# A change to a kernel

A Trainium2 kernel in Tile. Each change is traced through the code before it is run; then its result is given, and at the end why.

## The inputs

From the reference program:

~~~python
D_MODEL = 1024
BATCH = 1
SEQ = 1024
DEPTH = 1
MEM_LEN = 256
CHUNK = 128
SG_GROUPS = 8
SG_GROUP_DIM = 64
SG_WIDTH = SG_GROUPS * SG_GROUP_DIM
MLA_HEADS = 8
MLA_NOPE = 64
MLA_ROPE = 32
MLA_V = 64
MLA_QK = MLA_NOPE + MLA_ROPE
MLA_Q_RANK = 384
MLA_KV_RANK = 256
MLA_WIDTH = MLA_HEADS * MLA_V
MEM_HEADS = 4
MEM_HEAD_DIM = 128
MEM_WIDTH = MEM_HEADS * MEM_HEAD_DIM
N_BRANCH = 3
D_FF = 2816
ROPE_BASE = 10000.0
EPS = 1e-6
Q_BLOCK = 128
NEG = -1e30
COL_U = 0
COL_V = COL_U + SG_WIDTH
COL_CQ = COL_V + SG_WIDTH
COL_CKV = COL_CQ + MLA_Q_RANK
COL_KR = COL_CKV + MLA_KV_RANK
COL_QM = COL_KR + MLA_ROPE
COL_GATE = COL_QM + MEM_WIDTH
IN_COLS = COL_GATE + N_BRANCH * D_MODEL
kernel_name = "hybrid_gated_sgu_mla_memxattn_macaron"
_drawn_inputs = setup_inputs
def setup_inputs(seed: int = 0) -> dict:
    key = jax.random.key(seed)
    ks = iter(jax.random.split(key, 40))
    def nrm(shape, scale):
        return jax.random.normal(next(ks), shape, jnp.float32) * scale
    def gain(n):
        return 1.0 + nrm((DEPTH, n), 0.05)
    L = DEPTH
    d = D_MODEL
    x = nrm((BATCH, SEQ, d), 1.0)
    mem = nrm((BATCH, MEM_LEN, d), 1.0)
    offset = jax.random.randint(next(ks), (BATCH, 1), 0, 1024, dtype=jnp.int32)
    positions = offset + jnp.arange(SEQ, dtype=jnp.int32)[None, :]
    return {
        "x": x,
        "mem": mem,
        "positions": positions,
        "ffn1_norm": gain(d),
        "ffn1_w_gu": nrm((L, d, 2 * D_FF), d ** -0.5),
        "ffn1_w_down": nrm((L, D_FF, d), D_FF ** -0.5),
        "mix_norm": gain(d),
        "w_in": nrm((L, d, IN_COLS), d ** -0.5),
        "b_gate": nrm((L, N_BRANCH * d), 0.02),
        "sg_ln_g": gain(SG_WIDTH),
        "sg_ln_b": nrm((L, SG_WIDTH), 0.02),
        "sg_w": nrm((L, SG_GROUPS, CHUNK, CHUNK), 0.5 * CHUNK ** -0.5),
        "sg_b": 1.0 + nrm((L, SG_GROUPS, CHUNK), 0.1),
        "mla_cq_norm": gain(MLA_Q_RANK),
        "mla_w_uq": nrm((L, MLA_Q_RANK, MLA_HEADS * MLA_QK), MLA_Q_RANK ** -0.5),
        "mla_ckv_norm": gain(MLA_KV_RANK),
        "mla_w_ukv": nrm((L, MLA_KV_RANK, MLA_HEADS * (MLA_NOPE + MLA_V)), MLA_KV_RANK ** -0.5),
        "mla_q_norm": gain(MLA_QK),
        "mla_k_norm": gain(MLA_QK),
        "mem_norm": gain(d),
        "mem_w_kv": nrm((L, d, 2 * MEM_WIDTH), d ** -0.5),
        "mem_q_norm": gain(MEM_HEAD_DIM),
        "mem_k_norm": gain(MEM_HEAD_DIM),
        "w_branch_a": nrm((L, SG_WIDTH, d), SG_WIDTH ** -0.5),
        "w_branch_b": nrm((L, MLA_WIDTH, d), MLA_WIDTH ** -0.5),
        "w_branch_c": nrm((L, MEM_WIDTH, d), MEM_WIDTH ** -0.5),
        "w_out": nrm((L, d, d), d ** -0.5),
        "ffn2_norm": gain(d),
        "ffn2_w_gu": nrm((L, d, 2 * D_FF), d ** -0.5),
        "ffn2_w_down": nrm((L, D_FF, d), D_FF ** -0.5),
    }
def setup_inputs(seed=0):
    import zlib
    import numpy as np
    out = dict(_drawn_inputs(seed))
    spreads = {}
    factors = {'ffn1_norm': 2.752,
     'b_gate': 8.0,
     'sg_ln_g': 53.845,
     'sg_ln_b': 200.0,
     'mla_cq_norm': 8.0,
     'mla_ckv_norm': 8.0,
     'mla_q_norm': 8.0,
     'mla_k_norm': 8.0,
     'mem_norm': 8.0,
     'mem_q_norm': 8.0,
     'mem_k_norm': 8.0,
     'ffn2_norm': 3.354,
     'sg_b': 8.0}
    for name, (base, spread) in spreads.items():
        noise = np.random.default_rng([zlib.crc32(name.encode()), seed]).standard_normal(out[name].shape)
        drawn = base * np.exp(spread * noise) if base else spread * noise
        out[name] = __import__('jax').numpy.asarray(drawn.astype(out[name].dtype))
    for name, factor in factors.items():
        out[name] = (out[name] * factor).astype(out[name].dtype)
    return out
~~~

## The kernel

This version passes the check below. Parts that the changes do not touch are left out, as marked.

~~~python
from contextlib import ExitStack, nullcontext
import concourse.bass as bass
import concourse.tile as tile
from concourse import mybir
from concourse._compat import with_exitstack
from concourse.masks import make_identity
F32 = mybir.dt.float32
F32R = mybir.dt.float32r
BF16 = mybir.dt.bfloat16
I32 = mybir.dt.int32
ACT = mybir.ActivationFunctionType
ALU = mybir.AluOpType
AXX = mybir.AxisListType.X
P = 128
D = 1024
S = 1024
DT = D // P
NT = S // P
F = 2816
FT = F // P
SGW = 512
SGG = 8
H = 8
NOPE = 64
ROPE = 32
QK = NOPE + ROPE
VD = 64
QR = 384
KVR = 256
MH = 4
MD = 128
ML = 256
# ... lines 33 to 40 left out
RW = (LW + SGW) // 2
RSQRT = 1573622528.0
class Kernel:
    def __init__(self, ctx, tc, a, out):
        self.tc, self.nc, self.a, self.out, self.last, self.hold, self.queue = tc, tc.nc, a, out, None, None, None
# ... lines 46 to 50 left out
        self.wp = pool("wp")
        self.tp = pool("tp")
        self.ps = pool("ps", 1, space=bass.MemoryType.PSUM)
        self.dram = pool("dram", 1, space=bass.MemoryType.DRAM)
    def h4(self, dt=F32):
        return self.hp.tile([P, 2, 512], dt, name="h4", tag="h", bufs=16)
    def hrows(self):
        t = [[self.h4(F32R) for _ in range(2)] for _ in range(DT // 2)]
        return [tuple(x[:, d % 2] for x in t[d // 2]) for d in range(DT)]
    def x4(self, dt=F32):
        return self.xp.tile([P, 2, 512], dt, name="x4", tag="x", bufs=10)
    def split_pair(self, room=None):
        return tuple((room or self.x4)(F32R).rearrange("p a w -> p (a w)") for _ in range(2))
    def raw(self):
        return self.wp.tile([P, D], F32, name="raw", tag="raw", bufs=3)
    def wide(self, tag):
        return self.wp.tile([P, D], F32R, name=tag, tag=tag, bufs=5)
    def row(self):
        return self.tp.tile([P, 512], F32, name="t", tag="t", bufs=6)
    def fetch(self, src, rooms=()):
        n, width = src.shape[1:]
        per, rooms = D // width, list(rooms)
        for k0 in range(0, n, per):
            m = min(per, n - k0)
            raw = rooms.pop(0)().rearrange("p a w -> p (a w)") if rooms else self.raw()
            raw = raw[:, :m * width]
            i = self.nc.sync.dma_start(raw, src[:, k0:k0 + m, :].rearrange("p k w -> p (k w)"))
            if self.queue is not None:
                self.after(i, self.queue)
            yield m, width, raw
    def load(self, src, tiles=None, **kw):
        return self.convert(self.fetch(src), tiles, **kw)
    def convert(self, fetched, tiles=None, pool=()):
        out, at = [], 0
        for m, width, raw in fetched:
            hi, lo = tiles() if tiles else (self.wide("whi"), self.wide("wlo"))
# ... lines 87 to 92 left out
    def parts(self, n):
        return [slice(i * 512 // n, (i + 1) * 512 // n) for i in range(n)]
# ... lines 95 to 98 left out
    def banks(self, name):
        return self.tc.tile_pool(name=name, bufs=1, space=bass.MemoryType.PSUM)
    def bank(self):
        return self.ps.tile([P, 512], F32, name="bank", tag="b", bufs=4)
    def split(self, hi, lo, src, eng=None):
        i = self.nc.scalar.copy(hi, src)
        if self.hold is not None:
            self.after(i, self.hold)
        return (eng or self.nc.vector).tensor_tensor(lo, src, hi.bitcast(F32), op=ALU.subtract)
# ... lines 108 to 115 left out
    def mm3(self, out, s, m, first, last, **kw):
        mmul = self.nc.tensor.matmul
        i = mmul(out, s[0], m[0], start=first, stop=False, **kw)
        mmul(out, s[0], m[1], start=False, stop=False, **kw)
        self.last = mmul(out, s[1], m[0], start=False, stop=last, **kw)
        return i
# ... lines 122 to 175 left out
        for _ in range(9):
# ... lines 177 to 186 left out
    def late_constants(self):
        nc, a, const = self.nc, self.a, self.const
        def load(name, shape):
            t = const.tile(shape, F32, name="c_" + name)
            nc.sync.dma_start(t, a[name])
            return t
# ... lines 193 to 215 left out
    def rope_tables(self, rope_g, pos_i, inv):
        nc, a, const, tc = self.nc, self.a, self.const, self.tc
        half = ROPE // 2
# ... lines 219 to 226 left out
        room = [self.row().rearrange("p (k t f) -> p k t f", k=4, t=NT) for _ in range(2)]
# ... lines 228 to 249 left out
        for key, unit in (("h", 2**22), ("m", 2**11), ("i", 1)):
            c = Fraction(unit) / (2 * pi)
            c -= round(c)
            hi = Fraction(round(c * 2**12), 2**12)
# ... lines 254 to 285 left out
    def rotate(self, eng, dst, src, tabs, shape, behind=None):
        half = ROPE // 2
# ... lines 288 to 293 left out
        rows, n = [self.row() for _ in range(2)], shape[-2] * shape[-1] * (shape[1] if nd == 4 else 1)
        dims = "p (t h f) -> p t h f" if nd == 4 else "p (t f) -> p t f"
        r = [rows[i // 2][:, i % 2 * n:(i % 2 + 1) * n].rearrange(dims, f=half, t=shape[1]) for i in range(4)]
        for y, x, c in zip(r, (x1, x2, x2, x1), (c1, s2, c2, s1)):
# ... lines 298 to 300 left out
        eng.tensor_tensor(o1, r[0], r[1], op=ALU.subtract)
        eng.tensor_tensor(o2, r[2], r[3], op=ALU.add)
    def norm_feed(self, acc, x, w, eng=None, late=False):
        sq = self.row()[:, :w]
        i = self.nc.scalar.activation(sq, x, ACT.Square)
        if late:
            self.after(i, self.last)
        if acc is None:
            return sq
        (eng or self.nc.vector).tensor_tensor(acc, acc, sq, op=ALU.add)
        return acc
    def token_sums(self, acc, late=False, bank=None, more=()):
        n = acc.shape[-1] // P
        b = (bank or self.bank)()[:, :n]
        for t in range(n):
            for m, x in enumerate((acc, *more)):
                i = self.nc.tensor.matmul(
                    b[:, t:t + 1], x[:, t * P:(t + 1) * P], self.ones, start=m == 0, stop=m == len(more))
                if late and t == m == 0:
                    self.after(i, self.last)
        self.final = i
        return b
    def turned_sums(self, acc, parts=1, late=False):
        nc, n = self.nc, acc.shape[-1] // P
        out = self.stat("ts", NT * 2)[:, :n * parts]
        for t0 in range(0, n, 4):
            m = min(4, n - t0)
            b = self.bank()
            for t in range(m):
                i = nc.tensor.transpose(b[:, t * P:(t + 1) * P], acc[:, (t0 + t) * P:(t0 + t + 1) * P], self.ident)
                if late and t0 == t == 0:
                    self.after(i, self.last)
            nc.vector.tensor_reduce(
                out[:, t0 * parts:(t0 + m) * parts],
                b[:, :m * P].rearrange("p (x d) -> p x d", d=P // parts), axis=AXX, op=ALU.add)
        self.final = i
        return out
    def norm_scale(self, r, late=False, bank=None):
        n = r.shape[-1]
        b = (bank or self.bank)()
        for t in range(n):
            i = self.nc.tensor.transpose(
                b[:, t * P:(t + 1) * P], r[:, t:t + 1].to_broadcast([P, P]), self.ident)
            if late and t == 0:
                self.after(i, self.last)
        self.final = i
        return b[:, :n * P]
    def after(self, i, first):
        self.tc.add_manual_dep(
            i.ins, first.ins.name,
            mybir.DependencyInfo(mybir.DependencyClass.NoSync, mybir.DependencyReason.DATA),
            reason="order on the engine")
    def norm_put(self, hi, lo, x, g, scale):
# ... lines 354 to 366 left out
    def qkv(self, lat, asides, p1):
        nc, a, tc = self.nc, self.a, self.tc
        half = ROPE // 2
# ... lines 370 to 373 left out
        with tc.tile_pool(name="qkvp", bufs=1) as p:
# ... lines 375 to 431 left out
    def branches(self, br, yt, sink):
# ... lines 433 to 435 left out
        def weights(d):
            if d not in w:
                self.queue = self.sig_mark
                x = self.load(a["w_branch"][br, d // 2])
                self.queue = None
                w[d // 2 * 2], w[d // 2 * 2 + 1] = x[:4], x[4:]
        weights(0)
        yield
        for n, (dt, hf) in enumerate(steps):
            for d, _ in steps[n:n + 2]:
                weights(d)
            sig = self.row()
# ... lines 448 to 452 left out
    def branch_pairs(self, br, yt, more, room, steps, sink):
        nc, a, w, t = self.nc, self.a, {}, {}
        for dt, hf in steps:
            if dt not in w:
                x = self.load(a["w_branch"][br, dt // 2])
                w[dt], w[dt + 1] = x[:4], x[4:]
            if dt not in t:
                t[dt] = [x() for x in ((self.x4, room) if room else (self.x4,) if dt % 2 == 0 else ())]
                for x, src in zip(t[dt], (self.sig[br * DT + dt], more[dt])):
                    nc.sync.dma_start(x, src)
            x = [x[:, hf] for x in t[dt]]
            for src in (self.sig[br * DT + dt], more[dt])[len(x):]:
                x.append(self.row())
                nc.sync.dma_start(x[-1], src[:, hf])
            sig, m = x
            b = self.bank()
            self.branch(b, w[dt], yt, hf)
            nc.vector.tensor_tensor(sig, sig, b, op=ALU.mult)
            nc.gpsimd.tensor_tensor(sig, sig, m, op=ALU.add)
            sink(dt, hf, t[dt][0] if room else sig)
            yield
    def branch(self, ps, wb, yt, hf):
        for j in range(4):
            self.mm3(ps, wb[j], tuple(x[:, hf * 512:hf * 512 + 512] for x in yt[j]), j == 0, j == 3)
# ... lines 477 to 495 left out
            def split(hf):
                vs[hf] = v8("v_hi", hf), v8("v_lo", hf)
                for i, v in enumerate(rows[hf]):
                    self.v_mark = self.split(*(x[:, 2 * i:2 * i + 2] for x in vs[hf]), v)
# ... lines 500 to 562 left out
        ts = [self.wide(n).bitcast(F32) for n in ("whi", "wlo")]
        for t, src in zip(ts, srcs):
# ... lines 565 to 569 left out
        nc.gpsimd.tensor_tensor(ts[0], ts[0], ts[1], op=ALU.add)
        yield ts[0]
    def rounded(self, src, dst, scaled=None):
        nc = self.nc
        hi, lo = self.wide("whi"), self.wide("wlo")
        n = src.shape[1] * src.shape[2]
        hi, lo = hi[:, :n], lo[:, :n]
# ... lines 577 to 585 left out
    def parts_of(self, src, width, room=None):
        n = src.shape[-1]
        ts = [t[:, :n] for t in (room() if room else (self.wide("whi"), self.wide("wlo")))]
# ... lines 589 to 593 left out
        jobs = [self.rounded(self.a["mem_w_kv"][g][:, 2 * c:2 * c + 2], self.wkv[g, c])
                for g in range(2) for c in range(4)]
# ... lines 596 to 607 left out
        when = {}
        for first, some in ((0, jobs), (1, small)):
# ... lines 610 to 629 left out
        v, row = self.nc.vector, self.row()
# ... lines 631 to 635 left out
        half = lambda o: slice(o * P // 2, (o + 1) * P // 2)
# ... lines 637 to 654 left out
        ts = [[self.h4(F32R) for _ in range(2)] for _ in range(2)]
        for t, src in zip(ts, self.mrows):
# ... lines 657 to 661 left out
        def product(w):
            ps = self.mm()
            for d in range(DT):
                for i in range(2):
                    s = tuple(x[d][:, i * P:(i + 1) * P] for x in mt)
                    self.mm3(ps[:, i], s, w[d], d == 0, d == DT - 1)
            return ps
        ps = product(w + self.mem_weights(0, [None], 3))
# ... lines 670 to 675 left out
        ps = product(w)
# ... lines 677 to 688 left out
        for c, room in enumerate(rooms):
# ... lines 690 to 698 left out
        for ts, src in zip(qs, self.mq):
# ... lines 700 to 764 left out
        for _ in filler:
# ... lines 766 to 772 left out
    def attention(self, products):
        nc, tc = self.nc, self.tc
        for _ in range(11):
# ... lines 776 to 788 left out
        with tc.tile_pool(name="att", bufs=1) as p:
# ... lines 790 to 835 left out
            def turn(h, j):
                prs, out = st[h, j], []
                for c in range(j + 1):
                    if c % 2 == 0:
                        hi, lo = (self.wide(n).rearrange("p (c q) -> p c q", c=2) for n in ("whi", "wlo"))
                    b = self.bank()
                    order = (2 * c + 1, 2 * c)
                    for s, kk in enumerate(order):
                        for t in range(2):
                            if kk <= 2 * j + t:
                                at = (2 * s + t) * P
# ... lines 847 to 855 left out
            def value(h, j):
# ... lines 857 to 870 left out
                if h % 2 and j % 2:
# ... lines 872 to 884 left out
                    cols = slice((j - 1) * 2 * P, (j + 1) * 2 * P)
# ... lines 886 to 908 left out
    def mixer(self, lat):
# ... lines 910 to 914 left out
        md, mc = dt([DT, P, 2, 512], "md"), dt([DT, P, 2, 512], "mc")
        def asides():
            lat.turn(1)
            self.mem_t = self.mem_rows()
            yield
            pair = lambda: self.split_pair(self.h4)
            self.mem_w = self.mem_weights(0, [pair] * 3)
            yield
        def sink_a(d, f, sig, ps):
            nc.vector.tensor_tensor(sig, sig, ps, op=ALU.mult)
            nc.sync.dma_start(md[d][:, f], sig)
        def sink_c(d, f, rows):
            if f:
                nc.sync.dma_start(mc[d], rows)
        with tc.tile_pool(name="pv", bufs=1) as self.pv:
            half = ROPE // 2
            for hf in range(2):
                t = slice(hf * 4, hf * 4 + 4)
                self.rotate(
                    nc.gpsimd, lat.krr[:, t], lat.kr[:, t], [x[:, t] for x in self.rope["k"]], [P, NT // 2, half])
            with tc.tile_pool(name="q1", bufs=1) as p1:
                last = self.qkv(lat, asides(), p1)
                with tc.tile_pool(name="sgu", bufs=1) as p:
                    yc = self.sgu(lat.v, p, sink_a, last)
# ... lines 939 to 970 stand in the diff
                self.out[c - n + 1:c + 1, :, cols].rearrange("c p t -> p c t"),
                rows.t[half, c // 2][:, c % 2 - n + 1:c % 2 + 1])
    def run(self):
        nc, tc, a = self.nc, self.tc, self.a
        x1d, x2d = (self.dram.tile([2, DT // 2, P, 2, 512], F32, name=n) for n in ("x1d", "x2d"))
        def from_input(rows, half, p):
            cols = slice(half * 512, half * 512 + 512)
            nc.sync.dma_start(
                rows.take(half, p), a["x"][2 * p:2 * p + 2, :, cols].rearrange("c p t -> p c t"))
        def keep(dst, rows, half, c):
            if c % 2:
                nc.sync.dma_start(dst[half, c // 2], rows.t[half, c // 2])
        with tc.tile_pool(name="f1", bufs=1) as fp, self.banks("f1ps") as self.pm:
            self.constants()
            g_ffn1 = self.const.tile([P, DT], F32, name="g_ffn1")
            norm = OpNorm(self, Rows(self), lambda: g_ffn1, True)
            ffn = SwiGLU(self, a["ffn1_w_gu"], a["ffn1_w_down"], fp, norm, 1)
            ffn.start(
                lambda half, p: from_input(norm.t, half, p),
                lambda: nc.scalar.dma_start(g_ffn1, a["ffn1_norm"]))
            ffn.up(4, self.weight_jobs())
            late = self.late_constants()
# ... lines 993 to 995 left out
            gates = Gates(self, a["w_gate"], fp, norm)
            def sink(half, c):
                add = norm.square(half, c, 2 if (half, c) == (1, DT - 1) else 1)
                keep(x1d, rows, half, c)
                return add
            def root():
                norm.root(0)
            def turn():
                norm.turn(0)
                scale = self.row()
                nc.scalar.copy(scale, norm.s[0])
                norm.s[0] = scale
            do = lambda f, *x: lambda: f(*x)
            sums = []
            def step(n):
                if not sums:
                    sums.append(gates.sum_steps(1))
                for _ in range(n):
                    next(sums[0], None)
            E = mybir.EngineType
            with tc.manual_schedule(engines={E.PE, E.SP, E.DVE, E.Activation}):
# ... lines 1017 to 1045 stand in the diff
                    (0, 1), (), ([(0, "a")], [(1, "a")]),
                    [lambda: None, lambda: ffn.fetch(2, [self.x4] * 2)],
                    turn=5, third=(2, None, [lambda: ffn.spill(0, ffn.w4, nc.vector)]), count=2)
            ffn.up(3)
            rows = Rows(self)
            with tc.manual_schedule(engines={E.PE, E.SP, E.DVE, E.Activation}):
                ffn.down(
                    rows, lambda half, p: nc.sync.dma_start(rows.take(half, p), x2d[half, p]),
                    lambda half, c: self.store(rows, half, c))
class Rows:
    def __init__(self, k):
        self.k, self.t = k, {}
    def take(self, half, p):
        self.t[half, p] = t = self.k.x4()
        return t
    def __call__(self, half, c):
        return self.t[half, c // 2][:, c % 2]
class OpNorm:
    def __init__(self, k, rows, gain, scaled=False):
        self.k, self.x, self.t, self.gain, self.scaled = k, rows, rows, gain, scaled
        self.acc, self.r, self.s, self.op, self.rows = {}, {}, {}, {}, {}
        self.more = []
    def feed(self, half, c, parts=1):
        self.square(half, c, parts)()
    def square(self, half, c, parts=1):
        k, acc = self.k, self.acc
        sq, x = k.row(), self.x(half, c)
        for n in k.parts(parts):
            k.nc.scalar.activation(sq[:, n], x[:, n], ACT.Square)
        def add():
            if half in acc:
                for n in k.parts(parts):
                    k.nc.vector.tensor_tensor(acc[half][:, n], acc[half][:, n], sq[:, n], op=ALU.add)
            else:
                acc[half] = sq
        def keep():
            self.more.append(sq)
        add.keep = keep
        return add
    def tokens(self, half):
        k = self.k
        more, self.more = self.more, []
        if half == 0 and not self.scaled:
            self.s[half] = k.turned_sums(self.acc.pop(half), late=True)
        else:
            self.s[half] = k.token_sums(self.acc.pop(half), late=k.last is not None, more=more)
    def root(self, half):
        self.r[half] = self.k.rms(self.s[half], 4, D)
    def sums(self, half):
        self.tokens(half)
        self.root(half)
    def turn(self, half):
        k = self.k
        self.s[half] = k.norm_scale(self.r[half], late=k.last is not None)
    def norm(self, half, p):
        t, s, v = self.t.t[half, p], self.s[half], self.k.nc.vector
        if self.scaled:
            v.tensor_tensor(t, t, s.unsqueeze(1).to_broadcast([P, 2, 512]), op=ALU.mult)
            return t
        for k in range(2):
            c = 2 * p + k
            v.scalar_tensor_tensor(
                t[:, k], in0=t[:, k], scalar=self.gain()[:, c:c + 1], in1=s, op0=ALU.mult, op1=ALU.mult)
        return t
    def put(self, name, p, src, room=None):
        self.put_later(name, p, src, room)()
    def put_later(self, name, p, src, room=None):
        k = self.k
        hi, lo = ((room or k.h4)(F32R) for _ in range(2))
        self.op.setdefault(name, {})[p] = (hi, lo)
        return k.split_later(hi, lo, src)
    def first(self):
        return [lambda: self.sums(0), lambda: self.turn(0), lambda: self.part(0), lambda: self.part(1)]
    def high(self, p):
        self.rows[p] = [self.norm(0, 2 + p)]
    def low(self, p):
        b12 = self.norm(0, p)
        self.k.nc.vector.tensor_tensor(b12, self.rows[p][0], b12, op=ALU.subtract)
        self.rows[p].append(b12)
# ... lines 1125 to 1131 left out
    def t2(self, p):
# ... lines 1133 to 1135 left out
    def t1(self, p):
# ... lines 1137 to 1139 left out
    def t4(self, p):
# ... lines 1141 to 1143 left out
class Seven:
    def __init__(self, k, w, pool, norm):
        self.k, self.nc, self.norm, self.w, self.pool = k, k.nc, norm, w, pool
        self.quad, self.made, self.mark, self.extra = {}, {}, None, []
    def w4(self, dt=F32):
        return self.pool.tile([P, 2, 512], dt, name="w4", tag="w4", bufs=11)
    def raw(self):
        return self.k.raw().rearrange("p (a w) -> p a w", a=2)
    def fetch(self, f, rooms=None):
        t = [room() for room in rooms or [self.k.x4] * 4]
        for p in range(2):
            self.nc.sync.dma_start(t[p], self.w[f][:, 2 * p:2 * p + 2])
        self.quad[f] = t
    def sums(self, f, rooms=None, order="3241"):
        for _ in self.sum_steps(f, rooms, order):
# ... lines 1159 to 1164 left out
        of = {"3": (s3, a11, a21, ALU.subtract), "2": (s2, a22, s3, ALU.subtract),
              "4": (s4, a12, s2, ALU.subtract), "1": (s1, a21, a22, ALU.add)}
# ... lines 1167 to 1172 left out
    def weights(self, f, part, room=None):
        d, low = self.weights_later(f, part, room)
        low()
        return d
    def weights_later(self, f, part, room=None):
        k, q = self.k, self.quad[f]
        src, names = {
            "a": (q[0], ("a11", "a12")), "s": (q[2:3], ("s2", "s1")), "t": (q[3:], ("s3", "s4")),
            "l": (q[1][:, :1], ("a22",))}[part]
        src, n = src[0] if part in "st" else src, len(names)
        hi, lo = (room(F32R) if room else k.wide(x).rearrange("p (a w) -> p a w", a=2) for x in ("whi", "wlo"))
        hi, lo = hi[:, :n], lo[:, :n]
        return {x: (hi[:, i], lo[:, i]) for i, x in enumerate(names)}, k.split_later(hi, lo, src)
    def product(self, out, w, name, op, first=True, js=range(4)):
        for j in js:
            m = tuple(x[:, j % 2] for x in self.norm.op[op][j // 2])
            s = tuple(x[:, j * P:(j + 1) * P] for x in w[name])
            self.k.mm3(out, s, m, first and j == 0, j == 3, skip_group_check=True)
    def add(self, out, x, y):
        return self.nc.vector.tensor_tensor(out, x, y, op=ALU.add)
    def unit(self, f):
        for _ in self.unit_steps(f):
            pass
    def unit_steps(self, f, after=False):
# ... lines 1197 to 1205 left out
        p1 = k.row()
# ... lines 1207 to 1238 left out
        k, nc, norm = self.k, self.nc, self.norm
        w, asides = dict(w), list(asides)
        x, y, a, z, p1, v1, low = ({} for _ in range(7))
# ... lines 1242 to 1268 left out
        def put(name, src, room=None):
            for p in range(2):
                norm.put(name, p, src[p], room)
        aside()
        b11 = [norm.norm(1, p) for p in range(2)]
# ... lines 1274 to 1277 left out
        b21 = [norm.norm(1, 2 + p) for p in range(2)]
# ... lines 1279 to 1282 left out
        t2 = [norm.t2(p) for p in range(2)]
# ... lines 1284 to 1293 left out
        t1 = [norm.t1(p) for p in range(2)]
# ... lines 1295 to 1304 left out
        t4 = []
# ... lines 1306 to 1323 left out
        for _ in range(3):
# ... lines 1325 to 1327 left out
        for _ in steps:
# ... lines 1329 to 1345 left out
        for _ in steps:
# ... lines 1347 to 1354 left out
    def first(self, f):
        x4, w4, raw = self.k.x4, self.w4, self.raw
        self.fetch(f, ([raw, raw, raw, x4], [w4, w4, x4, x4])[f])
    def turned(self, f, part, room=None):
        self.w0.setdefault(f, {}).update(self.weights(f, part, room))
    def emit(self, f, i, half, row, ps, into=None):
# ... lines 1361 to 1382 left out
    def parts(self, dst, t, gain):
        k = self.k
        qs = k.wide("whi"), k.wide("wlo")
        k.split_gain(*qs, t.rearrange("p a w -> p (a w)"), gain)
        for x, q in zip(qs, dst):
            self.nc.sync.dma_start(q, x.bitcast(F32))
    def run(self):
        k, norm, x4, w4 = self.k, self.norm, self.k.x4, self.w4
        units = [3, 4, ZQ // 2, 5, 6, ZQ // 2 + 1, 7, 8, ZC // 2, *range(9, ZQ // 2), ZU // 2, ZU // 2 + 1]
        rows, pairs, got = k.mem_squares(), [k.query_squares(self.z, p) for p in range(2)], []
        mem, cq = k.row_jobs(), k.latent_squares(self.z)
        jobs = {0: [rows], 1: [rows], 4: [mem[0]], 5: [mem[0], pairs[0]], 6: [pairs[0]], 7: [mem[1]],
                8: [mem[1], pairs[1]], 9: [pairs[1]], 10: [cq], 11: [cq]}
        sums = {2: k.mem_root, 7: lambda t: k.query_roots(0, t), 10: lambda t: k.query_roots(1, t), 12: k.latent_sums}
        E = mybir.EngineType
        with k.tc.manual_schedule(engines={E.PE}):
# ... lines 1399 to 1417 left out
        for n, room in zip(ns, rooms):
# ... lines 1419 to 1422 left out
        k, nc, norm, rw = self.k, self.nc, self.norm, self.rw
        A11, A21, A22, A12, S2 = range(0, 10, 2)
        tt, act = nc.vector.tensor_tensor, nc.scalar.activation
# ... lines 1426 to 1435 left out
        def product(out, w, name, first=False, ps=range(2)):
            for p in ps:
                for t in range(4):
                    for i in range(2):
                        s = tuple(x[:, i, t * P:(t + 1) * P] for x in norm.op[name][p])
                        k.mm3(out[t][:, :RW], s, w[2 * p + i], first and p + i == 0, p + i == 2, skip_group_check=True)
        def room(take, w=RW):
            ts = [take() for _ in range(2)]
            return [ts[t // 2][:, t % 2, :w] for t in range(4)], ts
# ... lines 1445 to 1447 left out
        h4, w4, lat = k.h4, self.w4, Latents(k, self.cq)
# ... lines 1449 to 1456 left out
        p1, high = room(h4)
# ... lines 1458 to 1467 left out
        v1, _ = room(w4)
# ... lines 1469 to 1508 left out
        self.k, self.src, self.v, self.xs, self.scaled = k, src, {}, {}, {}
# ... lines 1510 to 1521 left out
        at = slice(half * 4, half * 4 + 4)
# ... lines 1523 to 1537 left out
    def load(self):
        k = self.k
        self.cq = [k.split_pair() for _ in range(2)]
        for ts, src in zip(self.cq, self.src):
            for t, x in zip(ts, src):
                k.nc.sync.dma_start(t.bitcast(F32), x)
    def turn(self, half, bank=None):
# ... lines 1545 to 1548 left out
        cols = slice(half * 512, half * 512 + 512)
# ... lines 1550 to 1553 left out
class SwiGLU(Seven):
    KT = FT // 2
# ... lines 1556 to 1568 left out
    def emit(self, f, i, half, row, ps, into=None):
# ... lines 1570 to 1583 left out
    def start(self, load_x, load_g):
        k, nc, norm, E = self.k, self.nc, self.norm, mybir.EngineType
        v = nc.vector
        bank = {0: [k.bank() for _ in range(2)], 1: [k.single() for _ in range(2)]}
        scale, gate, gains, adds = [], [], [], []
        def feed(half, c):
            add = norm.square(half, c)
            x, g = norm.x(half, c), norm.gain()[:, c:c + 1]
            if half == 0 and c < 5:
                v.tensor_scalar(x, x, g, None, op0=ALU.mult)
                add()
            elif half == 0:
                add()
                gains.append(lambda: nc.scalar.activation(x, x, ACT.Copy, scale=g))
                if c != 6:
                    for gain in gains:
                        gain()
                    gains.clear()
            else:
                adds.append(add if c < 6 else add.keep)
                nc.scalar.activation(x, x, ACT.Copy, scale=g)
# ... lines 1605 to 1607 left out
        def rows(half, cs, group=1):
# ... lines 1609 to 1615 left out
        def first(n):
            for t, i in zip(self.quad[0], (n, 1 - n)):
                at = 2 * (t is self.quad[0][1]) + i
                nc.sync.dma_start(t[:, i], self.w[0][:, at])
        def keep(half):
            if not scale:
                scale.append(k.x4())
            nc.scalar.copy(scale[0][:, 1 - half], norm.s[half])
# ... lines 1624 to 1638 left out
        with k.tc.manual_schedule(engines={E.PE, E.DVE, E.Activation, E.SP}):
# ... lines 1640 to 1670 left out
            b22, t3 = norm.rows.pop(0)
# ... lines 1672 to 1693 left out
            self.units(
                (1, 2), {**w, 2: {}}, ((), [(2, "t")]),
                [lambda: next(steps, None), lambda: (keep(1), self.fetch(3, [k.x4] * 2))], 4, (3, None, [amid]), 0)
            self.spill(0, self.w4, v)
            self.spill(1, None, v)
    def spill(self, j, room=None, eng=None):
        nc = self.nc
        h1, h2 = self.hid.pop(2 * j), self.hid.pop(2 * j + 1)
        ta, tb = (room or self.raw)(), self.w4()
        b11, b12, b21, b22 = h1[:, 0], h1[:, 1], h2[:, 0], h2[:, 1]
        sub = lambda d, x, y: (eng or nc.gpsimd).tensor_tensor(d, x, y, op=ALU.subtract)
        t1, t2, t3, t4 = ta[:, 0], ta[:, 1], tb[:, 0], tb[:, 1]
        sub(t1, b12, b11)
        sub(t2, b22, t1)
        sub(t3, b22, b12)
        sub(t4, b21, t2)
        for n, t in (("b11", b11), ("b21", b21), ("b22", b22), ("t3", t3), ("t1", t1), ("t2", t2), ("t4", t4)):
            nc.sync.dma_start(self.td[n][:, j], t)
    def up(self, first, jobs={}):
        with self.k.tc.manual_schedule(engines={mybir.EngineType.PE}):
            for f in range(first, FT):
                if f not in self.quad:
                    self.fetch(f)
                self.extra += jobs.get(f - first, [])
# ... lines 1718 to 1724 stand in the diff
        steps = [range(j, min(j + 2, KT)) for j in range(0, KT, 2)]
        last = len(steps) - 1
        tt = nc.vector.tensor_tensor
        sub = lambda q, d, a, b: tt(q[d], q[a], q[b], op=ALU.subtract)
        loops = [
            (A11, "b11", (A11, A21), lambda q: sub(q, A11, A11, A21)),
            (A11, "t3", (A22,), lambda q: tt(q[A21], q[A21], q[A22], op=ALU.add)),
            (A21, "t1", (A12,), lambda q: sub(q, A11, A22, A11)),
            (A11, "t2", (), lambda q: sub(q, A11, A12, A11)),
            (A11, "b22", (), None),
            (A12, "b21", (), None),
            (A22, "t4", (), None)]
        order = [(n, s) for n in range(len(loops)) for s in range(len(steps))]
        todo, ready, split, acts, late = list(order), {}, {}, {}, []
        for n in range(len(loops)):
            for s in range(len(steps)):
                acts[n, s] = []
        def fetch(n, s):
            js = steps[s]
            for i in loops[n][2]:
                for j in js:
                    if len(quad[j]) == i:
                        t = (k.h4 if i < 2 or j < 5 else self.w4)()
                        quad[j] += [t[:, 0], t[:, 1]]
                    f, h = 2 * j + i // 2, (0, 1, 1, 0)[i]
                    nc.sync.dma_start(quad[j][i], self.w_down[f][:, h * 512:h * 512 + 512])
            t = self.w4()[:, :len(js)]
            nc.sync.dma_start(t, self.td[loops[n][1]][:, js[0]:js[0] + len(js)])
            ready[n, s] = t
# ... lines 1754 to 1770 left out
        def loop(n):
            then = loops[n][3]
            banks, held = [(k.single if n % 2 else k.bank)() for _ in range(4)], []
            for s, js in enumerate(steps):
# ... lines 1775 to 1777 left out
                if loads and n in (1, 2):
                    load(*loads.pop(0))
                if (n, s) in pre:
                    flush()
                for f in pre.get((n, s), ()):
                    f()
                held += split.pop((n, s))
                if (n, s) != order[-2]:
                    for c in range(4):
                        cols = slice(c * P, c * P + P)
                        for j, wh, wl, th, tl in held:
                            k.mm3(banks[c], (wh[:, cols], wl[:, cols]), (th, tl), j == 0, j == KT - 1)
# ... lines 1790 to 1792 left out
                        then(quad[j])
                if (n, s) == order[-3]:
                    prepare(n, s + 1)
                    prepare(n, s + 2)
                elif s < last - 1:
                    prepare(n, s + 1)
# ... lines 1799 to 1805 stand in the diff
            return banks
        def acc(c, half, b, parts=1):
            y = x(half, c)
            for n in k.parts(parts):
                nc.vector.scalar_tensor_tensor(y[:, n], in0=b[:, n], scalar=0.5, in1=y[:, n], op0=ALU.mult, op1=ALU.add)
        def plan(n, per, *fs):
            fs = [lambda c=c, f=f: f(c) for c in range(4) for f in fs]
            for i, f in enumerate(fs):
                acts[n, next(s for s in range(len(steps)) if i < sum(per[:s + 1]))].append(f)
        def first(b):
            def f(c):
                if not r:
                    t = [self.w4() for _ in range(2)]
                    r.extend(t[i // 2][:, i % 2] for i in range(4))
                nc.scalar.activation(r[c], b[c], ACT.Copy, scale=0.5)
            return f
# ... lines 1822 to 1825 left out
        def more(half, c0):
# ... lines 1827 to 1840 left out
        for _ in range(3):
# ... lines 1842 to 1863 left out
def layout(inputs):
# ... lines 1865 to 1871 left out
    def cols(w, width):
        k, n = w.shape
        return c(w.reshape(k // P, P, n // width, width).transpose(2, 1, 0, 3))
# ... lines 1875 to 1881 left out
    w = i["w_in"].reshape(D, -1)
    at = 0
    w_u, at = w[:, at:at + SGW], at + SGW
    w_v, at = w[:, at:at + SGW], at + SGW
    w_cq, at = w[:, at:at + QR], at + QR
    x = np.concatenate([w[:, at:at + KVR + ROPE], w_cq[:, 2 * P:], w_v], 1)
    x = x.reshape(2, 2, 2, P, 2, RW).transpose(4, 0, 1, 3, 2, 5).reshape(2, 2, 2, P, 2 * RW)
    r["w_rows"], at = c(np.stack([x[0, 0], x[1, 0], x[1, 1], x[0, 1]])), at + KVR + ROPE
    w_qm, at = w[:, at:at + MH * MD], at + MH * MD
    w = np.concatenate([w[:, at:], w_qm, w_u, w_cq[:, :2 * P]], 1).reshape(2, 4, P, ZB // 2, 2, P).transpose(3, 2, 4, 0, 1, 5)
    w = np.stack([w[:, :, 0, 0], w[:, :, 0, 1], w[:, :, 1, 1], w[:, :, 1, 0]], 2)
    r["w_gate"] = c(w.reshape(ZB // 2, P, 4, 512))
    r["b_gate"] = c(i["b_gate"].reshape(3 * DT, P).T)
    for n in ("sg_ln_g", "sg_ln_b", "mla_ckv_norm", "mla_q_norm", "mla_k_norm"):
        r[n] = i[n].reshape(-1)
    r["sg_w"] = c(i["sg_w"].reshape(SGG, P, P).transpose(2, 0, 1))
    r["sg_b"] = c(i["sg_b"].reshape(SGG, P).T)
    w = cols(i["mla_w_uq"].reshape(QR, H * QK), H * QK // 2)
    r["mla_w_uq"] = c(w.transpose(1, 0, 2, 3).reshape(P, 2 * QR // P, H * QK // 2))
    r["mla_w_ukv"] = cols(i["mla_w_ukv"].reshape(KVR, H * (NOPE + VD)), H * (NOPE + VD) // 2)
    r["mem_w_kv"] = cols(i["mem_w_kv"].reshape(D, 2 * MH * MD), MH * MD)
    for n in ("mem_q_norm", "mem_k_norm"):
# ... lines 1904 to 1910 stand in the diff
    import concourse.bacc as _bacc
    import concourse.tile as _tile
    from concourse import mybir as _mybir
    from concourse.bass_utils import run_bass_kernel_spmd as _run
    nc = _bacc.Bacc("TRN2", target_bir_lowering=False, num_devices=1, dynamic_dma_scratch_size=1024)
    arrays, aps = {}, {}
# ... lines 1917 to 1921 left out
    out = nc.dram_tensor("out_0_dram", (DT, P, S), F32, kind="ExternalOutput").ap()
# ... lines 1923 to 1925 left out
    return np.ascontiguousarray(r.results[0]["out_0_dram"].reshape(D, S).T).reshape(1, S, D)
~~~

## The check

Each version is built for the chip and then run in the instruction-level simulator with its race detector on. The run must end, and the outputs must be finite and agree with the reference within bounds. A version can fail by a data race, a semaphore race, a deadlock, NaN or inf, wrong values, a read of memory that it has not written, or a refusal by the build. The simulator fills memory that was never written with NaN and refuses most reads of bytes that still belong to an earlier tile. Tile gives a tile its slot at its first write; tiles of one tag take their slots in the order in which the code first writes them, while other ready work may be reordered; a deadlock over slots is found when the kernel is built.

## Change 1, to the kernel above

~~~diff
--- before.py
+++ after.py
@@ -939,32 +939,152 @@
         each = [(d, f) for d in range(DT) for f in range(2)]
         first = [(d, f) for f in range(2) for d in range(4)]
         yb = self.attention(self.branch_pairs(2, yc, md, self.x4, first + each[8:], sink_c))
-        merged = [self.hrows() for _ in range(2)]
-        for _ in self.branch_pairs(
-                1, yb, mc, None, each, lambda d, f, x: self.split(*merged[f][d], x)):
-            pass
-        return merged
-    def project(self, merged, norm, sink):
-        nc, a = self.nc, self.a
-        tasks = []
-        for half in range(2):
-            for c in range(DT):
-                w = self.load(a["w_out"][c])
-                b = self.bank()
-                for k in range(DT):
-                    self.mm3(b, w[k], merged[half][k], k == 0, k == DT - 1)
-                x, parts = norm.x(half, c), 2 if (half, c) == (1, DT - 1) else 1
-                for n in self.parts(parts):
-                    nc.vector.tensor_tensor(x[:, n], x[:, n], b[:, n], op=ALU.add)
-                norm.feed(half, c, parts)
-                sink(half, c)
-                if tasks:
-                    tasks.pop(0)()
-            tasks = norm.first() if half == 0 else tasks
-        for t in tasks:
-            t()
+        return yb, mc
+    def out_jobs(self):
+        self.wo = self.dram.tile([7, 2, 2, P, D], F32, name="wo")
+        A11, A12, A22, A21 = range(4)
+        parts = ((A11,), (A11, A21, A22), (A21, A22), (A11, A21, A22, A12), (A11, A21), (A12,), (A22,))
+        def job(n, g):
+            x = self.raw()
+            src = self.a["w_out"][g]
+            self.nc.sync.dma_start(x, src[parts[n][0]])
+            for i in parts[n][1:]:
+                self.nc.gpsimd.dma_start(x, src[i], accum_op=ALU.add)
+            yield
+            hi = self.wide("whi")
+            lo = x.bitcast(F32R)
+            self.split(hi, lo, x)
+            for d, t in zip(self.wo[n, g], (hi, lo)):
+                self.nc.sync.dma_start(d, t.bitcast(F32))
+            yield
+        jobs = [job(n, g) for n in range(7) for g in range(2)]
+        when = {}
+        for i, j in enumerate(jobs):
+            q = 4 + i * 5 // 3
+            for at, k in ((q, 1), (q + 4, 0)):
+                at = when.setdefault((at // 6, at % 6), [])
+                at.insert(0 if k == 0 else len(at), lambda j=j: next(j))
+        return when
+    def merge(self, yb, mc, room, norm, load, sink):
+        nc, tt, h4 = self.nc, self.nc.vector.tensor_tensor, self.h4
+        names = ("b11", "b12", "b22", "b21")
+        raw = {n: [room() for _ in range(2)] for n in names}
+        w, op, x, banks = {}, {}, norm.x, {}
+        def put(name, p, src):
+            hi, lo = h4(F32R), h4(F32R)
+            op.setdefault(name, {})[p] = (hi, lo)
+            self.split(hi, lo, src)
+        def branch(name, k):
+            top, col = name[1] == "2", name[2] == "2"
+            dt, hf = 4 * top + k, int(col)
+            if dt not in w:
+                y = self.load(self.a["w_branch"][1, dt // 2])
+                w[dt], w[dt + 1] = y[:4], y[4:]
+            if k % 2 == 0:
+                branch.sig = self.x4()
+                for i in range(2):
+                    nc.sync.dma_start(branch.sig[:, i], self.sig[DT + dt + i][:, hf])
+            sig, m = branch.sig[:, k % 2], self.row()
+            nc.sync.dma_start(m, mc[dt][:, hf])
+            b = self.bank()
+            self.branch(b, w[dt], yb, hf)
+            tt(sig, sig, b, op=ALU.mult)
+            nc.gpsimd.tensor_tensor(raw[name][k // 2][:, k % 2], sig, m, op=ALU.add)
+        def weights(n):
+            out = []
+            for g in range(2):
+                ts = self.wide("whi"), self.wide("wlo")
+                for t, src in zip(ts, self.wo[n, g]):
+                    nc.sync.dma_start(t.bitcast(F32), src)
+                out += [tuple(t[:, u * 512:u * 512 + 512] for t in ts) for u in range(2)]
+            return out
+        def product(key, take, ws, name, first, last=True):
+            if first:
+                banks[key] = [None] * 4
+            for u in range(4):
+                if first:
+                    banks[key][u] = take()
+                for k in range(4):
+                    m = tuple(t[:, k % 2] for t in op[name][k // 2])
+                    s = tuple(t[:, k * P:(k + 1) * P] for t in ws[u])
+                    self.mm3(banks[key][u], s, m, first and k == 0, k == 3, skip_group_check=True)
+                yield u, banks[key][u]
+        def add(half, c, b, sign=ALU.add, parts=1):
+            y = x(half, c)
+            for n in self.parts(parts):
+                tt(y[:, n], y[:, n], b[:, n], op=sign)
+        for k in range(4):
+            branch("b11", k)
+            if k % 2:
+                put("b11", k // 2, raw["b11"][k // 2])
+        for k in range(4):
+            branch("b12", k)
+        ws = weights(0)
+        for k in range(4):
+            branch("b22", k)
+            if k % 2:
+                p = k // 2
+                b11, b12, b22 = (raw[n][p] for n in ("b11", "b12", "b22"))
+                tt(b12, b12, b22, op=ALU.subtract)
+                tt(b11, b12, b11, op=ALU.subtract)
+                put("t2", p, b11)
+        for k in range(4):
+            branch("b21", k)
+        load()
+        p1 = []
+        w2 = weights(1)
+        for u, b in product("a", self.single, ws, "b11", True):
+            p1.append(self.row())
+            nc.scalar.copy(p1[u], b)
+        for p in range(2):
+            b11, b22 = raw["b11"][p], raw["b22"][p]
+            put("b22", p, b22)
+            nc.vector.scalar_tensor_tensor(b22, in0=b22, scalar=-1.0, in1=b11, op0=ALU.mult, op1=ALU.subtract)
+        op["b22"], late = {}, op["b22"]
+        for p in range(2):
+            put("t1", p, raw["b22"][p])
+        op["b22"] = late
+        ws = weights(2)
+        for u, b in product("x", self.bank, w2, "t2", True):
+            add(1, 2 * u + 1, b, ALU.subtract)
+        for u in range(4):
+            nc.gpsimd.tensor_tensor(x(0, 2 * u), x(0, 2 * u), p1[u], op=ALU.add)
+        for p in range(2):
+            put("t3", p, raw["b12"][p])
+        w2 = weights(3)
+        for u, b in product("x", None, ws, "t1", False):
+            add(0, 2 * u + 1, b, ALU.subtract)
+        for u in range(4):
+            nc.gpsimd.tensor_tensor(x(0, 2 * u + 1), x(0, 2 * u + 1), p1[u], op=ALU.subtract)
+        for p in range(2):
+            put("b21", p, raw["b21"][p])
+            tt(raw["b21"][p], raw["b21"][p], raw["b11"][p], op=ALU.add)
+        ws = weights(4)
+        for u, b in product("x", None, w2, "b22", False):
+            add(0, 2 * u, b)
+            norm.feed(0, 2 * u)
+        for u in range(4):
+            nc.gpsimd.tensor_tensor(x(1, 2 * u + 1), x(1, 2 * u + 1), p1[u], op=ALU.subtract)
+        for p in range(2):
+            put("t4", p, raw["b21"][p])
+        w2 = weights(5)
+        for u, b in product("y", self.bank, ws, "t3", True):
+            add(0, 2 * u + 1, b)
+            norm.feed(0, 2 * u + 1)
+            sink(0, 2 * u + 1)
+        ws = weights(6)
+        tasks = norm.first()
+        for u, b in product("a", None, w2, "b21", False):
+            add(1, 2 * u, b)
+            norm.feed(1, 2 * u)
+            tasks.pop(0)()
+        for u, b in product("y", None, ws, "t4", False):
+            parts = 2 if u == 3 else 1
+            add(1, 2 * u + 1, b, parts=parts)
+            norm.feed(1, 2 * u + 1, parts)
+            sink(1, 2 * u + 1)
     def store(self, rows, half, c):
-        cols = slice(half * 512, half * 512 + 512)
+        cols = slice(512 - half * 512, 1024 - half * 512)
         n = 1 if half == 1 and c >= DT - 2 else 2
         if n == 1 or c % 2:
             self.nc.sync.dma_start(
@@ -1017,29 +1137,34 @@
                 ffn.down(
                     rows, lambda half, p: from_input(rows, half, p), sink,
                     {(5, 2): [do(norm.tokens, 0), root], (5, 3): [turn]},
-                    {(1, 0): [do(gates.first, 0)], (1, 4): [do(gates.sums, 0)],
+                    {(5, 0): [do(gates.first, 0)], (5, 2): [do(gates.sums, 0)],
                      (5, 3): [do(norm.high, 0), do(norm.low, 0)], (5, 4): [do(norm.apart, 0), do(gates.first, 1)],
                      (5, 5): [do(norm.high, 1)], (6, 0): [do(norm.low, 1)], (6, 1): [do(norm.apart, 1)],
                      (6, 2): [do(gates.turned, 0, "t", self.h4)], (6, 3): [do(step, 1)],
                      (6, 4): [do(gates.turned, 0, "a"), do(step, 3)]},
-                    late)
+                    late, self.out_jobs())
                 gates.units(
                     (0, 1), {0: gates.w0[0], 1: {}}, ([(1, "t")], [(1, "a")]),
                     [lambda: None, do(gates.fetch, 2, [self.x4, gates.w4])], turn=5, third=(2, [self.x4, gates.w4], ()))
             latents = gates.run()
             self.sig, self.z, self.mq = gates.z, gates.z, gates.q
         with self.banks("mixps") as self.pm:
-            merged = self.mixer(latents)
+            yb, mc = self.mixer(latents)
         with tc.tile_pool(name="f2", bufs=1) as fp, self.banks("f2ps") as self.pm:
             rows = Rows(self)
-            for half in range(2):
-                for p in range(DT // 2):
-                    nc.sync.dma_start(rows.take(half, p), x1d[half, p])
             norm = OpNorm(self, rows, lambda: self.g_ffn2)
             ffn = SwiGLU(self, a["ffn2_w_gu"], a["ffn2_w_down"], fp, norm, 2)
-            for f in range(2):
-                ffn.fetch(f, [ffn.w4] * 4)
-            self.project(merged, norm, lambda half, c: keep(x2d, norm.t, half, c))
+            def load():
+                for half, p in ((1, 0), (1, 1), (1, 2), (1, 3), (0, 0), (0, 1), (0, 2), (0, 3)):
+                    nc.sync.dma_start(rows.take(half, p), x1d[1 - half, p])
+            def sink(half, c):
+                if (half, c) == (0, 1):
+                    ffn.fetch(0, [ffn.w4] * 4)
+                elif (half, c) == (0, 3):
+                    ffn.fetch(1, [ffn.w4] * 4)
+                keep(x2d, norm.t, half, c)
+            with tc.manual_schedule(engines={mybir.EngineType.PE}):
+                self.merge(yb, mc, ffn.w4, norm, load, sink)
             E = mybir.EngineType
             with tc.manual_schedule(engines={E.PE, E.DVE, E.Activation}):
                 ffn.units(
@@ -1718,7 +1843,7 @@
                 self.unit(f)
                 if f % 2 and f < FT - 1:
                     self.spill(f // 2)
-    def down(self, rows, load, sink, pre={}, post={}, aside=iter(())):
+    def down(self, rows, load, sink, pre={}, post={}, aside=iter(()), jobs={}):
         k, nc, KT = self.k, self.nc, self.KT
         A11, A21, A22, A12 = range(4)
         quad, r, x = [[] for _ in range(KT)], [], rows
@@ -1799,7 +1924,7 @@
                 if s == last - 1 and n + 1 < len(loops):
                     prepare(n, last)
                     prepare(n + 1, 0)
-                for act in [*acts[n, s], *post.get((n, s), ())]:
+                for act in [*acts[n, s], *post.get((n, s), ()), *jobs.get((n, s), ())]:
                     act()
                 if n > 0:
                     next(aside, None)
@@ -1904,7 +2029,9 @@
         r[n] = i[n].reshape(MD, 1)
     w = np.stack([cols(i["w_branch_" + n].reshape(-1, D), P) for n in "abc"])
     r["w_branch"] = c(w.reshape(3, DT // 2, 2, P, 4, P).transpose(0, 1, 3, 2, 4, 5)).reshape(3, DT // 2, P, 8, P)
-    r["w_out"] = cols(i["w_out"].reshape(D, D), P)
+    w = i["w_out"].reshape(2, 4, P, 2, 2, 2, P).transpose(3, 5, 0, 2, 4, 1, 6)
+    w = np.stack([w[:, 0, 0], w[:, 0, 1], w[:, 1, 1], w[:, 1, 0]], 1)
+    r["w_out"] = c(w.reshape(2, 4, P, D))
     return r
 def kernel(**inputs):
     import numpy as np
~~~

### Trace

1. The diff, in order.
- `mixer` returns `yb, mc` instead of the split `merged` rows; the third branch loop and `project` go.
- `out_jobs` is new: DRAM tile `wo`, raw tiles (tag "raw", 3), wide tiles (tags "whi"/"wlo", 5), accumulating DMAs on gpsimd.
- `merge` is new: `w4` (11), `h4` (16), `x4` (10), rows "t" (6), PSUM tag "b" (4) through `self.bank`, and `self.single`.
- `store` swaps the column halves.
- `run`: the gate fetch and sums move from (1,0)/(1,4) to (5,0)/(5,2), `out_jobs()` goes to `down`, rows load from `x1d[1 - half, p]`, and `merge` runs under a PE manual schedule.
- `down` takes `jobs`; `layout` re-blocks `w_out`.

2. Weight layout. `w_out` is reshaped to (k half, k chunk, P, g, u, parity, col) and transposed to (g, parity, k half, P, u, k chunk, col). The stack order is A11, A12, A22, A21, which matches `A11, A12, A22, A21 = range(4)`. A row is u*512 + k*128 + col, as `ts` slices `u * 512` and `product` slices `k * P`. The output chunk is 2*(2g+u)+parity, matching `x(half, 2 * u + parity)`. This closes.

3. Are the signs right when all `parts` are sums? Write s = A21+A22 and T = B12-B22-B11.
- P1 = A11·B11.
- X1 = (A11+s)T.
- `in0=b22, scalar=-1.0` minus T gives t1 = B11-B12. Hence X2 = X1 + s(B11-B12) = A11·T - s·B22.
- X3 = X2 + (A11+s+A12)B22, so C12 = P1+X3 = A11·B12+A12·B22.
- C22 = -X2-P1+(A11+A21)(B12-B22) = A21·B12+A22·B22.
- t4 = B21+T, so C21 = -X1-P1+Y2 = A21·B11+A22·B21.
- C11 = P1+A12·B21.

The algebra is right. In-place reuse holds too: `put("b11", ...)` precedes the overwrite of raw b11, and `put("b22", p, b22)` precedes the negation.

4. Halves. `x1d[1 - half, p]` puts token columns 512 to 1023 in half 0. C12 and C22 go to `x(0, ...)`, while C11 and C21 go to `x(1, ...)`. `x2d` is kept and reloaded under the new index, and `store` writes half 0 to 512:1024. Consistent.

5. `out_jobs` slots. There are 14 jobs with q = 4, 5, 7, 9, 10, 12, ..., 25, each ending at q+4. At q = 7 jobs 0, 1 and 2 hold the three raws. At 9 job 1 ends, and `at.insert(0 ...)` puts the end before the start of job 3. The last end is 29, that is (4,5); `gates.first(0)`, which takes three raws, is now at (5,0), step 30. No overflow arises there. The accumulating DMAs are issued from gpsimd, where the Trainium skill's DMA page requires accumulation to go. That page also says an accumulate beside another access of the same bytes loses writes unless the earlier semaphore is waited on. Each accumulate here writes the same tile `x`, so it has a tracked dependency on the previous writer. The in-place `lo = x.bitcast(F32R)` is read and written element for element by one instruction, after `hi` was copied.

6. SBUF rotation in `merge`.
- h: b11, t2, b22 and t1 make 16 tiles. t3 takes slots of b11, whose only reader on PE is the first product; b21 and t4 likewise come after readers that precede them on PE.
- whi/wlo: two pairs for dt 0..3, two for `weights(0)`, one for dt 4/5 make 5. The pair for dt 6/7 takes the slot of dt 0/1, last read in "b12", which is earlier on PE. Each later `weights(n)` waits only for an earlier product.
- t: four p1, one `acc`, one `sq` make 6, which fits.
- w4: eight raw tiles, then eight fetched ones. By the first `sink(0, 1)` the last reads of the raws (`put("t4", ...)` included) are already written. No cycle appears.
- x4: `branch.sig` rotates, and the eight row tiles come after the last branch. Where `yb` lives is left out, but all its reads come before `load()`.

7. PSUM tag "b", the four tiles of `self.bank`. The branches use one each and release it after the multiply. Product "x" takes four: `banks[key][u] = take()`. They are last read in `add(0, 2 * u, b)` after the b22 product, so they are free when "y" starts. `product("y", self.bank, ws, "t3", True)` then takes all four again. These are not finished: `product("y", None, ws, "t4", False)` accumulates into the same four tiles. So from the t3 product to the t4 product tag "b" has no free slot. "a" sits in `self.single`.

8. Does anything ask for a "b" bank in that window? The code between them is:
`tasks = norm.first()` and `for u, b in product("a", None, w2, "b21", True/False)` with `tasks.pop(0)()`. The call passes False. At u = 0 the task is `self.sums(0)`, then `tokens(0)`. This norm is `OpNorm(self, rows, lambda: self.g_ffn2)`, so `scaled` is False and half is 0. The branch taken is `k.turned_sums(self.acc.pop(half), late=True)`. Its line `b = self.bank()` asks for a fifth "b" tile, first written by `nc.tensor.transpose(b[...], acc[...], self.ident)`. At u = 1 `norm_scale` asks for another through `(bank or self.bank)()`, with no bank given.

9. Could the transposes be placed after the t4 product, when the y banks free up? Outside a manual schedule ready work may pass blocked work, and `late` only puts the transpose after `self.last`. But `merge` is called inside `with tc.manual_schedule(engines={mybir.EngineType.PE})`, so PE keeps the written order. That order is: a/b21 for u = 0, transposes of `turned_sums`, a/b21 for u = 1, transposes of `norm_scale`, a/b21 for u = 2 and 3, then y/t4 for u = 0 to 3. The transpose needs a y bank released. Bank y[0] is released after `add(1, 1, b)` reads the t4 product for u = 0. That product stands behind the transpose on PE. The wait is circular.

10. Could a y bank free earlier? After the t3 product it is read by `add(0, 2 * u + 1, b)`, but the same tile object is written by the t4 matmuls, and a release depends on all accessors. The tag has `bufs=4` in the printed `bank`, and a tile is [P, 512] F32, one full bank. No slot is spare. The contrast in ffn1 is clear: `norm.tokens` runs at (5,2), when loop 5 uses `k.single` and tag "b" is not carried across.

11. The remaining places. The removed `project` ran the same tasks without a PE manual schedule, with one "b" bank per chunk, so nothing carried over. `part(0)` and `part(1)` have lines left out; they come later than the transposes of `turned_sums`.

12. Weighing. Algebra, layout, halves and SBUF rotation close. The slot cycle on PSUM tag "b" is independent of timing: four y banks held across the transposes of `turned_sums`, with the releasing matmuls fixed behind them on PE. It would be met while the build assigns slots, before any value is computed. The forecast is a deadlock.

Verdict before the run: it deadlocks (chance of passing: 4 in 100).

### Result

The version deadlocked.

~~~text
DeadlockException: Deadlock detected!
Tile bank_13468 (needed by I-13469, InstMatmult from kernel.py::330) is waiting for a slot of tag 'b' of pool 'ps' (bufs=4); all of that tag's slots are held by bank_13360, bank_13384, bank_13408, bank_13426.
Tile whi_13652 (needed by I-13654, InstTensorCopy from kernel.py::109) is waiting for a slot of tag 'whi' (without tag= or offset=, a tile's tag is its name) of pool 'wp' (bufs=5); all of that tag's slots are held by whi_13352, whi_13356, whi_13444, whi_13448, whi_13644.
If the tiles on a line above must be live at the same time, raise bufs= for their tag or give some of them another tag.
  line 2050, in kernel: with _tile.TileContext(nc, schedule_with_timeline_sim=True) as tc:
~~~

## Trying a fix

Steps 7 to 9 found it. `bank_13468`, needed by the transpose at `kernel.py::330`, finds the four "b" slots held by the "y" banks. The added `tasks = norm.first()` inside `product("a", ...)` set it off; the sums and turn need `self.single` slots released by `add(1, 2 * u, b)`.

~~~diff
--- before.py
+++ after.py
@@ -321,10 +321,10 @@
         self.final = i
         return b
-    def turned_sums(self, acc, parts=1, late=False):
+    def turned_sums(self, acc, parts=1, late=False, bank=None):
         nc, n = self.nc, acc.shape[-1] // P
         out = self.stat("ts", NT * 2)[:, :n * parts]
         for t0 in range(0, n, 4):
             m = min(4, n - t0)
-            b = self.bank()
+            b = (bank or self.bank)()
             for t in range(m):
                 i = nc.tensor.transpose(b[:, t * P:(t + 1) * P], acc[:, (t0 + t) * P:(t0 + t + 1) * P], self.ident)
@@ -1074,5 +1074,5 @@
             sink(0, 2 * u + 1)
         ws = weights(6)
-        tasks = norm.first()
+        tasks = norm.first(self.single)
         for u, b in product("a", None, w2, "b21", False):
             add(1, 2 * u, b)
@@ -1208,19 +1208,19 @@
         add.keep = keep
         return add
-    def tokens(self, half):
+    def tokens(self, half, bank=None):
         k = self.k
         more, self.more = self.more, []
         if half == 0 and not self.scaled:
-            self.s[half] = k.turned_sums(self.acc.pop(half), late=True)
+            self.s[half] = k.turned_sums(self.acc.pop(half), late=True, bank=bank)
         else:
-            self.s[half] = k.token_sums(self.acc.pop(half), late=k.last is not None, more=more)
+            self.s[half] = k.token_sums(self.acc.pop(half), late=k.last is not None, bank=bank, more=more)
     def root(self, half):
         self.r[half] = self.k.rms(self.s[half], 4, D)
-    def sums(self, half):
-        self.tokens(half)
+    def sums(self, half, bank=None):
+        self.tokens(half, bank)
         self.root(half)
-    def turn(self, half):
+    def turn(self, half, bank=None):
         k = self.k
-        self.s[half] = k.norm_scale(self.r[half], late=k.last is not None)
+        self.s[half] = k.norm_scale(self.r[half], late=k.last is not None, bank=bank)
     def norm(self, half, p):
         t, s, v = self.t.t[half, p], self.s[half], self.k.nc.vector
@@ -1240,6 +1240,6 @@
         self.op.setdefault(name, {})[p] = (hi, lo)
         return k.split_later(hi, lo, src)
-    def first(self):
-        return [lambda: self.sums(0), lambda: self.turn(0), lambda: self.part(0), lambda: self.part(1)]
+    def first(self, bank=None):
+        return [lambda: self.sums(0, bank), lambda: self.turn(0, bank), lambda: self.part(0), lambda: self.part(1)]
     def high(self, p):
         self.rows[p] = [self.norm(0, 2 + p)]
~~~

At u = 0 `add(1, 0, b)` is already the last use of the first "a" bank, so the transposes take its slot; by u = 1 another is free for `norm_scale`. Both waits point to earlier work on PE. The "whi" line of the message looks like a consequence of the blocked b21 product. Risks are the left-out body of `single`, the h tiles that the left-out `part` takes (likely eight, just fitting), and a fault in values hidden by the deadlock. Chance of passing: 77 in 100.

The patched version passed the check.

The run confirms that the two helpers can draw from `self.single` and that no second fault follows, though the patched version was not run on a chip. The patch cures the fault, adds no manual dependency and keeps the change whole; the transposes now wait for a slot that `add(1, 2 * u, b)` frees. The line `tasks = norm.first()` stands before the loop over `product("a", ...)`, not inside it; the calls `tasks.pop(0)()` inside the loop ask for the banks. The `bank=bank` given to `token_sums` is not proven, since here `first` reaches only `turned_sums`. The eight h tiles named before the run and the body of `single` were guesses at left-out lines.

## Why change 1 failed

A slot is freed only after all accessors of its tile, as Tile's release rule has it, and the fixed PE order comes from the `manual_schedule` around `merge`. Before the change `project` drew one bank per chunk, finished with it in that chunk, and ran its tasks without a manual PE order, so no open accumulation stood behind a task's transposes.

On a chip. The build stops while the instructions are being ordered, so no program exists and nothing reaches a chip.

The trace in hindsight. The forecast was right. Step 9 decided it, on the bank demand found in step 8. Step 1 says that `out_jobs` takes wide tiles of tags "whi" and "wlo"; it takes only "whi", since `lo = x.bitcast(F32R)` reuses the raw tile, as step 5 says. Step 6 has one false claim: "Each later `weights(n)` waits only for an earlier product". `weights(1)` writes two whi tiles while dt 2/3 and dt 4/5 occupy slots, so it waits for branch matmuls, those of "b12" and "b21"; these too are earlier on PE, so the conclusion stands. The 5 whi tiles, 16 h tiles and 6 t tiles recount as stated. Steps 6 and 11 leave `yb` and `part` open because their lines are left out. The pass of the patched version supports the algebra, layout and half swap of steps 2 to 4.

To carry over. When accumulation tiles are kept open across other work under a manual PE order, count the tag's slots against every helper called in that gap, including those reached through a task list, and find what frees a slot before the helper's place in the order.
